# Sharing the copy of the expert tables into the joined DRAM table between the sync queue and the Pool queue

A Trainium2 kernel in raw Bass, reviewed for correctness before it was run.

## The reference

~~~python
import math
import jax, jax.numpy as jnp
from jax import lax
import numpy as np
D_MODEL = 1024
BATCH = 1
SEQ = 512
DEPTH = 1
SSM_WIDTH = D_MODEL // 2
SSM_GROUP = 16
SSM_GROUPS = SSM_WIDTH // SSM_GROUP
SSM_STATE = 64
DT_MIN = 1e-3
DT_MAX = 1e-1
MLA_HEADS = 8
MLA_NOPE = 64
MLA_ROPE = 32
MLA_V = 64
MLA_Q_LORA = 384
MLA_KV_LORA = 256
ROPE_THETA = 10000.0
Q_BLOCK = 128
N_BRANCHES = 2
IN_SPLITS = [SSM_WIDTH,
             SSM_WIDTH + MLA_Q_LORA,
             SSM_WIDTH + MLA_Q_LORA + MLA_KV_LORA,
             SSM_WIDTH + MLA_Q_LORA + MLA_KV_LORA + MLA_ROPE]
IN_WIDTH = SSM_WIDTH + MLA_Q_LORA + MLA_KV_LORA + MLA_ROPE + N_BRANCHES * D_MODEL
MEM_TOKENS = 256
MEM_HEADS = 4
MEM_HEAD_DIM = D_MODEL // MEM_HEADS
PEER_HEADS = 8
PEER_N_KEYS = 128
PEER_EXPERTS = PEER_N_KEYS * PEER_N_KEYS
PEER_KEY_DIM = 256
PEER_HALF = PEER_KEY_DIM // 2
PEER_TOPK = 16
PEER_TOKEN_BLOCK = 128
NORM_EPS = 1e-6
kernel_name = "hybrid_s5_mla_peer_encoder"
def rms_norm(x, g):
    xf = x.astype(jnp.float32)
    y = xf * lax.rsqrt(jnp.mean(xf * xf, axis=-1, keepdims=True) + NORM_EPS)
    return (y * g.astype(jnp.float32)).astype(x.dtype)
def rope_tables(positions):
    inv_freq = 1.0 / (ROPE_THETA ** (jnp.arange(0, MLA_ROPE, 2, dtype=jnp.float32) / MLA_ROPE))
    ang = positions.astype(jnp.float32)[..., None] * inv_freq
    return jnp.cos(ang), jnp.sin(ang)
def apply_rope(t, cos, sin):
    t1, t2 = jnp.split(t, 2, axis=-1)
    cos = cos.astype(t.dtype)
    sin = sin.astype(t.dtype)
    return jnp.concatenate([t1 * cos - t2 * sin, t2 * cos + t1 * sin], axis=-1)
def _complex_linear_combine(left, right):
    ar1, ai1, br1, bi1 = left
    ar2, ai2, br2, bi2 = right
    ar = ar2 * ar1 - ai2 * ai1
    ai = ar2 * ai1 + ai2 * ar1
    br = ar2 * br1 - ai2 * bi1 + br2
    bi = ar2 * bi1 + ai2 * br1 + bi2
    return (ar, ai, br, bi)
def s5_direction(u, lam_re, lam_im, log_dt, b_re, b_im, c_re, c_im, reverse):
    f32 = jnp.float32
    lam_re = lam_re.astype(f32); lam_im = lam_im.astype(f32)
    dt = jnp.exp(log_dt.astype(f32))[:, None]
    mag = jnp.exp(lam_re * dt)
    ar = mag * jnp.cos(lam_im * dt)
    ai = mag * jnp.sin(lam_im * dt)
    nr = ar - 1.0
    den = lam_re * lam_re + lam_im * lam_im
    fr = (nr * lam_re + ai * lam_im) / den
    fi = (ai * lam_re - nr * lam_im) / den
    b_re = b_re.astype(f32); b_im = b_im.astype(f32)
    bb_re = fr[..., None] * b_re - fi[..., None] * b_im
    bb_im = fr[..., None] * b_im + fi[..., None] * b_re
    bu_re = jnp.einsum('blgc,gpc->blgp', u, bb_re)
    bu_im = jnp.einsum('blgc,gpc->blgp', u, bb_im)
    L = u.shape[1]
    a_re = jnp.broadcast_to(ar[None, None], (1, L) + ar.shape)
    a_im = jnp.broadcast_to(ai[None, None], (1, L) + ai.shape)
    _, _, s_re, s_im = lax.associative_scan(
        _complex_linear_combine, (a_re, a_im, bu_re, bu_im), reverse=reverse, axis=1)
    return (jnp.einsum('blgp,gcp->blgc', s_re, c_re.astype(f32))
            - jnp.einsum('blgp,gcp->blgc', s_im, c_im.astype(f32)))
def mla_attention(q_nope, q_rope, k_nope, k_rope, v):
    Bsz, L, H, _ = q_nope.shape
    nb = L // Q_BLOCK
    scale = (MLA_NOPE + MLA_ROPE) ** -0.5
    def to_blocks(t):
        return jnp.moveaxis(t.reshape((Bsz, nb, Q_BLOCK) + t.shape[2:]), 1, 0)
    def block(qs):
        qn, qr = qs
        s = (jnp.einsum('bqhd,bkhd->bhqk', qn, k_nope, preferred_element_type=jnp.float32)
             + jnp.einsum('bqhr,bkr->bhqk', qr, k_rope, preferred_element_type=jnp.float32)) * scale
        p = jax.nn.softmax(s, axis=-1).astype(v.dtype)
        return jnp.einsum('bhqk,bkhd->bqhd', p, v)
    o = lax.map(block, (to_blocks(q_nope), to_blocks(q_rope)))
    return jnp.moveaxis(o, 0, 1).reshape(Bsz, L, H * MLA_V)
def mixer_block(xn, cos, sin, w_in, b_gate, lam_re, lam_im, log_dt, b_re, b_im, c_re, c_im,
                d_skip, w_ssm_glu, g_q_lora, w_uq, g_kv_lora, w_ukv, w_mla_o, w_out):
    Bsz, L, _ = xn.shape
    proj = xn @ w_in
    u_ssm, c_q, c_kv, k_rope, gate_logits = jnp.split(proj, IN_SPLITS, axis=-1)
    u = u_ssm.reshape(Bsz, L, SSM_GROUPS, SSM_GROUP).astype(jnp.float32)
    y = (s5_direction(u, lam_re[0], lam_im[0], log_dt[0], b_re[0], b_im[0], c_re[0], c_im[0], False)
         + s5_direction(u, lam_re[1], lam_im[1], log_dt[1], b_re[1], b_im[1], c_re[1], c_im[1], True))
    y = y.reshape(Bsz, L, SSM_WIDTH) + d_skip.astype(jnp.float32) * u_ssm.astype(jnp.float32)
    y = jax.nn.gelu(y).astype(xn.dtype)
    glu_val, glu_gate = jnp.split(y @ w_ssm_glu, 2, axis=-1)
    branch_ssm = glu_val * jax.nn.sigmoid(glu_gate)
    c_q = rms_norm(c_q, g_q_lora)
    q = (c_q @ w_uq).reshape(Bsz, L, MLA_HEADS, MLA_NOPE + MLA_ROPE)
    q_nope = q[..., :MLA_NOPE]
    q_rope = apply_rope(q[..., MLA_NOPE:], cos[:, :, None], sin[:, :, None])
    c_kv = rms_norm(c_kv, g_kv_lora)
    kv = (c_kv @ w_ukv).reshape(Bsz, L, MLA_HEADS, MLA_NOPE + MLA_V)
    k_nope = kv[..., :MLA_NOPE]
    v = kv[..., MLA_NOPE:]
    k_rope = apply_rope(k_rope, cos, sin)
    branch_mla = mla_attention(q_nope, q_rope, k_nope, k_rope, v) @ w_mla_o
    gates = jax.nn.sigmoid((gate_logits + b_gate).astype(jnp.float32)).astype(xn.dtype)
    g_ssm, g_mla = jnp.split(gates, N_BRANCHES, axis=-1)
    return (g_ssm * branch_ssm + g_mla * branch_mla) @ w_out
def memory_cross_attention(hn, memn, w_q, w_kv, w_o):
    Bsz, L, _ = hn.shape
    M = memn.shape[1]
    q = (hn @ w_q).reshape(Bsz, L, MEM_HEADS, MEM_HEAD_DIM)
    k, v = jnp.split(memn @ w_kv, 2, axis=-1)
    k = k.reshape(Bsz, M, MEM_HEADS, MEM_HEAD_DIM)
    v = v.reshape(Bsz, M, MEM_HEADS, MEM_HEAD_DIM)
    s = jnp.einsum('blhd,bmhd->bhlm', q, k, preferred_element_type=jnp.float32) * (MEM_HEAD_DIM ** -0.5)
    p = jax.nn.softmax(s, axis=-1).astype(v.dtype)
    o = jnp.einsum('bhlm,bmhd->blhd', p, v).reshape(Bsz, L, D_MODEL)
    return o @ w_o
def peer_ffn(hn, w_q, sub_keys, u_emb, v_emb):
    Bsz, L, D = hn.shape
    tokens = hn.reshape(-1, PEER_TOKEN_BLOCK, D)
    def block(xc):
        T = xc.shape[0]
        q = (xc @ w_q).reshape(T, PEER_HEADS, 2, PEER_HALF)
        s = jnp.einsum('thsd,hsnd->thsn', q, sub_keys, preferred_element_type=jnp.float32)
        s1, i1 = lax.top_k(s[:, :, 0], PEER_TOPK)
        s2, i2 = lax.top_k(s[:, :, 1], PEER_TOPK)
        cand_s = (s1[..., :, None] + s2[..., None, :]).reshape(T, PEER_HEADS, PEER_TOPK * PEER_TOPK)
        cand_i = (i1[..., :, None] * PEER_N_KEYS + i2[..., None, :]).reshape(T, PEER_HEADS, PEER_TOPK * PEER_TOPK)
        top_s, pos = lax.top_k(cand_s, PEER_TOPK)
        idx = jnp.take_along_axis(cand_i, pos, axis=-1)
        gate = jax.nn.softmax(top_s, axis=-1)
        u = jnp.take(u_emb, idx, axis=0)
        act = jax.nn.gelu(jnp.einsum('thkd,td->thk', u, xc).astype(jnp.float32))
        vv = jnp.take(v_emb, idx, axis=0)
        return jnp.einsum('thk,thkd->td', (gate * act).astype(vv.dtype), vv)
    return lax.map(block, tokens).reshape(Bsz, L, D)
def setup_inputs(seed: int = 0) -> dict:
    key = jax.random.key(seed)
    ks = iter(jax.random.split(key, 48))
    def nrm(shape, std):
        return std * jax.random.normal(next(ks), shape, jnp.float32)
    def gain(shape):
        return 1.0 + nrm(shape, 0.02)
    G, P, Cg = SSM_GROUPS, SSM_STATE, SSM_GROUP
    x = nrm((BATCH, SEQ, D_MODEL), 1.0)
    mem = nrm((BATCH, MEM_TOKENS, D_MODEL), 1.0)
    positions = jnp.broadcast_to(jnp.arange(SEQ, dtype=jnp.int32)[None, :], (BATCH, SEQ))
    g_mix = gain((DEPTH, D_MODEL))
    w_in = nrm((DEPTH, D_MODEL, IN_WIDTH), D_MODEL ** -0.5)
    b_gate = nrm((DEPTH, N_BRANCHES * D_MODEL), 0.02)
    ssm_lam_re = -0.5 + nrm((DEPTH, 2, G, P), 0.01)
    ssm_lam_im = math.pi * jnp.arange(P, dtype=jnp.float32) + nrm((DEPTH, 2, G, P), 0.01)
    ssm_log_dt = jax.random.uniform(next(ks), (DEPTH, 2, G), jnp.float32,
                                    math.log(DT_MIN), math.log(DT_MAX))
    ssm_b_re = nrm((DEPTH, 2, G, P, Cg), (2 * Cg) ** -0.5)
    ssm_b_im = nrm((DEPTH, 2, G, P, Cg), (2 * Cg) ** -0.5)
    ssm_c_re = nrm((DEPTH, 2, G, Cg, P), P ** -0.5)
    ssm_c_im = nrm((DEPTH, 2, G, Cg, P), P ** -0.5)
    ssm_d = nrm((DEPTH, SSM_WIDTH), 1.0)
    w_ssm_glu = nrm((DEPTH, SSM_WIDTH, 2 * D_MODEL), SSM_WIDTH ** -0.5)
    g_q_lora = gain((DEPTH, MLA_Q_LORA))
    w_uq = nrm((DEPTH, MLA_Q_LORA, MLA_HEADS * (MLA_NOPE + MLA_ROPE)), MLA_Q_LORA ** -0.5)
    g_kv_lora = gain((DEPTH, MLA_KV_LORA))
    w_ukv = nrm((DEPTH, MLA_KV_LORA, MLA_HEADS * (MLA_NOPE + MLA_V)), MLA_KV_LORA ** -0.5)
    w_mla_o = nrm((DEPTH, MLA_HEADS * MLA_V, D_MODEL), (MLA_HEADS * MLA_V) ** -0.5)
    w_out = nrm((DEPTH, D_MODEL, D_MODEL), D_MODEL ** -0.5)
    g_mem_q = gain((DEPTH, D_MODEL))
    g_mem_kv = gain((DEPTH, D_MODEL))
    w_mem_q = nrm((DEPTH, D_MODEL, D_MODEL), D_MODEL ** -0.5)
    w_mem_kv = nrm((DEPTH, D_MODEL, 2 * D_MODEL), D_MODEL ** -0.5)
    w_mem_o = nrm((DEPTH, D_MODEL, D_MODEL), D_MODEL ** -0.5)
    g_peer = gain((DEPTH, D_MODEL))
    w_peer_q = nrm((DEPTH, D_MODEL, PEER_HEADS * PEER_KEY_DIM), D_MODEL ** -0.5)
    peer_sub_keys = nrm((DEPTH, PEER_HEADS, 2, PEER_N_KEYS, PEER_HALF), PEER_HALF ** -0.5)
    peer_u = nrm((DEPTH, PEER_EXPERTS, D_MODEL), D_MODEL ** -0.5)
    peer_v = nrm((DEPTH, PEER_EXPERTS, D_MODEL), PEER_HEADS ** -0.5)
    g_final = gain((D_MODEL,))
    return {"x": x, "mem": mem, "positions": positions, "g_mix": g_mix, "w_in": w_in,
            "b_gate": b_gate, "ssm_lam_re": ssm_lam_re, "ssm_lam_im": ssm_lam_im,
            "ssm_log_dt": ssm_log_dt, "ssm_b_re": ssm_b_re, "ssm_b_im": ssm_b_im,
            "ssm_c_re": ssm_c_re, "ssm_c_im": ssm_c_im, "ssm_d": ssm_d, "w_ssm_glu": w_ssm_glu,
            "g_q_lora": g_q_lora, "w_uq": w_uq, "g_kv_lora": g_kv_lora, "w_ukv": w_ukv,
            "w_mla_o": w_mla_o, "w_out": w_out, "g_mem_q": g_mem_q, "g_mem_kv": g_mem_kv,
            "w_mem_q": w_mem_q, "w_mem_kv": w_mem_kv, "w_mem_o": w_mem_o, "g_peer": g_peer,
            "w_peer_q": w_peer_q, "peer_sub_keys": peer_sub_keys, "peer_u": peer_u,
            "peer_v": peer_v, "g_final": g_final}
def reference(x, mem, positions, g_mix, w_in, b_gate, ssm_lam_re, ssm_lam_im, ssm_log_dt,
              ssm_b_re, ssm_b_im, ssm_c_re, ssm_c_im, ssm_d, w_ssm_glu, g_q_lora, w_uq,
              g_kv_lora, w_ukv, w_mla_o, w_out, g_mem_q, g_mem_kv, w_mem_q, w_mem_kv, w_mem_o,
              g_peer, w_peer_q, peer_sub_keys, peer_u, peer_v, g_final):
    cos, sin = rope_tables(positions)
    h = x
    for l in range(DEPTH):
        h = h + mixer_block(rms_norm(h, g_mix[l]), cos, sin, w_in[l], b_gate[l],
                            ssm_lam_re[l], ssm_lam_im[l], ssm_log_dt[l], ssm_b_re[l], ssm_b_im[l],
                            ssm_c_re[l], ssm_c_im[l], ssm_d[l], w_ssm_glu[l], g_q_lora[l], w_uq[l],
                            g_kv_lora[l], w_ukv[l], w_mla_o[l], w_out[l])
        h = h + memory_cross_attention(rms_norm(h, g_mem_q[l]), rms_norm(mem, g_mem_kv[l]),
                                       w_mem_q[l], w_mem_kv[l], w_mem_o[l])
        h = h + peer_ffn(rms_norm(h, g_peer[l]), w_peer_q[l], peer_sub_keys[l], peer_u[l], peer_v[l])
    return rms_norm(h, g_final)
_drawn_inputs = setup_inputs
def setup_inputs(seed=0):
    import zlib
    import numpy as np
    out = dict(_drawn_inputs(seed))
    spreads = {}
    factors = {'g_mix': 4.445,
     'b_gate': 8.0,
     'ssm_lam_re': 64.0,
     'g_q_lora': 8.0,
     'g_kv_lora': 7.101,
     'g_mem_q': 6.92,
     'g_mem_kv': 5.505,
     'g_final': 7.659,
     'g_peer': 8.0}
    for name, (base, spread) in spreads.items():
        noise = np.random.default_rng([zlib.crc32(name.encode()), seed]).standard_normal(out[name].shape)
        drawn = base * np.exp(spread * noise) if base else spread * noise
        out[name] = __import__('jax').numpy.asarray(drawn.astype(out[name].dtype))
    for name, factor in factors.items():
        out[name] = (out[name] * factor).astype(out[name].dtype)
    return out
~~~

## The kernel before

This version passed the check below.

Parts that the change does not touch are left out, as marked.

~~~python
import math
from contextlib import ExitStack
import numpy as np
import concourse.bass as bass
import concourse.mybir as mybir
F32 = mybir.dt.float32
F32R = mybir.dt.float32r
I32 = mybir.dt.int32
U32 = mybir.dt.uint32
ALU = mybir.AluOpType
ACT = mybir.ActivationFunctionType
AX = mybir.AxisListType
P = 128
T, D = 512, 1024
NT, KD = T // P, D // P
EPS = 1e-6
SW, G, CG = 512, 32, 16
CH = P // CG
M = T // CH
LAGS = 2 * CH - 1
GB = 8
NB = G // GB
NH, NOPE, ROPE, HV = 8, 64, 32, 64
QL, KVL = 384, 256
QD = NOPE + ROPE
MT, MH, MD = 256, 4, 256
PH, NK, KH, TOPK = 8, 128, 128, 16
NHS = 2 * PH
NG = NT * PH
VEC = {}
_at = 0
for _n, _w in (("g_mix", 8), ("g_mem_q", 8), ("g_mem_kv", 8), ("g_peer", 8), ("b_gate", 16),
               ("g_q_lora", 3), ("g_kv_lora", 2)):
    VEC[_n] = (_at, _w)
    _at += _w
NVEC = _at
C_ID, C_IOTA, C_ROPE = 0, P, P + 16
NCONST = C_ROPE + 4
NEG = -3.0e38
TWO_PI = 2 * math.pi
PI_HI = 6.28125
PI_MID = round((TWO_PI - PI_HI) * 2 ** 20) / 2 ** 20
PI_LO = TWO_PI - PI_HI - PI_MID
ROUND = 1.5 * 2 ** 23
PI_CLAMP = 3.1415925
SLOTS = 3
TOPK_STEPS = 25
SLAB = 2048
RING = 12
DRING = 16
COPY_ROWS = 256
def host_constants():
    c = np.zeros((P, NCONST), np.float32)
    c[:, C_ID:C_ID + P] = np.eye(P, dtype=np.float32)
    c[:, C_IOTA:C_IOTA + 16] = np.arange(16, dtype=np.float32)
    freq = 1.0 / (np.float32(10000.0) ** (np.arange(0, ROPE, 2, dtype=np.float32) / np.float32(ROPE)))
    c[:, C_ROPE] = freq.astype(np.float32)[np.arange(P) % 16]
    cos_rows = slice(64, 96)
    c[cos_rows, C_ROPE + 1] = 0.25
    c[cos_rows, C_ROPE + 2] = math.pi / 2
    c[:, C_ROPE + 3] = 1.0
    c[96:112, C_ROPE + 3] = -1.0
    return c
LATENT_JOBS = [(("cq", 0), 0, 0), (("cq", 1), 0, 128), (("cq", 2), 1, 0),
               (("ckv", 0), 1, 128), (("ckv", 1), 2, 0), (("kr",), 2, 128)]
def psum_jobs():
    j = [("par",), ("vec",)]
    j += [("xT", k) for k in range(KD)] + [("C", 0), ("C", 1)]
    j += [("u", q) for q in range(4)]
    j += [("uT", q) for q in range(G // 4)]
    def latents(n):
        return [key for key, _, _ in LATENT_JOBS[2 * n:2 * n + 2]]
    def prep(b):
        return [("bT", b, r, s) for r in range(2) for s in range(2)] + [("D", b, s) for s in range(NB)]
    j += latents(0) + prep(0) + [("X", 0, 0), ("X", 0, 1)]
    for b in range(NB):
        if b + 1 < NB:
            j += latents(b + 1) + prep(b + 1) + [("X", b + 1, 0), ("X", b + 1, 1)]
        else:
            j += [("kvn",), ("qn",)]
        j += [("Y", b)]
    j += [("yt", q) for q in range(G // 4)] + [("yT", f) for f in range(4)]
    j += [("V", kt) for kt in range(NT)] + [("Q", 0), ("K", 0)]
    for i in range(NH * NT + 3):
        h, qt = divmod(i, NT)
# ... lines 86 to 112 left out
    for i in range(2 * KD - 4, MH * NT + 3):
        j += attend(i)
    j += [("mo", 0, n) for n in range(4)]
    j += [("mo", 1, 0), ("p0", 0, 0), ("p0", 0, 1), ("mo", 1, 1), ("q0", 0), ("s0", 0)]
    j += [("mo", 1, 2), ("mo", 1, 3), ("mo", 2, 0), ("mo", 3, 0)]
    j += [("p0", 1, 0), ("p0", 1, 1), ("mo", 2, 1), ("q0", 1), ("s0", 1)]
    j += [("mo", 3, 1), ("mo", 2, 3), ("mo", 3, 3), ("mo", 2, 2), ("mo", 3, 2)]
    j += [("pT", k) for k in range(KD)]
    return j
# ... lines 122 to 131 left out
def slab_plan():
# ... lines 133 to 135 left out
    for i in range(KD):
        s.append((("gates", i), ("split", "gm", i)))
        s.append((("mix", i), ("split", "mla", i)))
    for kind in ("out", "mk", "mv"):
        s += [((kind, n), ("split", kind, n)) for n in range(4)]
    s += [(("mq", n), ("split", "mq", 2 * n + 1)) for n in range(4)]
    s += [(("mo", n), ("mo", 3, n)) for n in range(2)]
    s.append((("pq", 0), ("pT", KD - 1)))
    return s
def rows(w, lo, hi):
    return w[:, lo:hi].rearrange("(k p) n -> p k n", p=P)
def encoder_layer(nc, x, mem, positions, g_mix, w_in, b_gate, ssm_lam_re, ssm_lam_im, ssm_log_dt,
                  ssm_b_re, ssm_b_im, ssm_c_re, ssm_c_im, ssm_d, w_ssm_glu, g_q_lora, w_uq,
                  g_kv_lora, w_ukv, w_mla_o, w_out, g_mem_q, g_mem_kv, w_mem_q, w_mem_kv, w_mem_o,
                  g_peer, w_peer_q, peer_sub_keys, peer_u, peer_v, g_final, consts, out):
    ctx = ExitStack()
    with ctx:
        def sb(name, *shape, dt=F32):
            return ctx.enter_context(nc.sbuf_tensor(name, list(shape), dt))
        def sem(name):
            return ctx.enter_context(nc.semaphore(name))
# ... lines 157 to 163 left out
        H = sb("H", P, NT, D)
        def shared(name, n, alias):
            with nc.sbuf_tensor(name, [P, n], F32) as plain:
# ... lines 167 to 170 left out
        FT = FTm[:, :].rearrange("p (k t) -> p k t", k=KD)
# ... lines 172 to 184 left out
        U = reg(0, G, M)
        cqT, ckvT = reg(2048, 3, T), reg(3584, 2, T)
        VB = [reg(4608, GB, CH, CG), reg(5632, GB, CH, CG)]
        bb = [reg(6656, G, CG), reg(7168, G, CG)]
        Cc = [reg(7680, G, CG), reg(8192, G, CG)]
        EXT = [reg(8704, GB, LAGS, CG), reg(10624, GB, LAGS, CG)]
        Wtmp = reg(27456, NB, CH, CG)
        BT = [reg(12544, GB, P), reg(13568, GB, P)]
# ... lines 193 to 195 left out
        Z = [reg(18688, GB * M), reg(19200, GB * M)]
# ... lines 197 to 207 left out
        dtrow = reg(28096, 2, parts=G)
        Wst = [[m[:, at + 1024 * r:at + 1024 * (r + 1)].rearrange("p (g j c) -> p g j c", g=GB, j=CH)
                for r in range(2)] for m, at in ((Hf, 0), (Hf, 2048), (WS, 0), (WS, 2048))]
        ustage = XN[:, 0:2048].rearrange("p (g q c) -> p g q c", g=G, q=4)
        lags = XN[0:CG, 0:GB * LAGS * CG].rearrange("p (g l c) -> p g l c", g=GB, l=LAGS)
# ... lines 213 to 217 left out
        V = reg(7680, NT, NH * HV)
        OTs = [reg(9728, 4, T, base=Rr), reg(26368, 4, T, base=Rr)]
        posb = reg(11776, T).bitcast(I32)
        TAB = reg(12288, T)
        tA, tB, tC = reg(12800, T), reg(13312, T), reg(13824, T)
        QT = [reg(14336, T), reg(14848, T)]
        KT = [reg(at, T) for at in (15360, 15872, 24576, 25088)]
        Pm = [reg(16384, T), reg(16896, T)]
        PT = [reg(17408, NT, T), reg(19456, NT, T)]
# ... lines 227 to 241 left out
        keyraw = reg(18944, NHS, KH)
        keysT = reg(20992, NHS, NK)
        qhs = [reg(0, T), reg(512, T)]
        qh2 = reg(0, 2, T)
        SC = reg(1024, NT, 2, NK)
        diag = [reg((2048 if i < 8 else 18432) + P * i, P) for i in range(DRING)]
        gprow = reg(23040, D)
        gfrow = reg(24064, D)
        prod = reg(25088, D)
        sc1, cand1 = reg(26112, NK), reg(26368, TOPK * TOPK)
        cand = reg(26624, TOPK * TOPK)
        eq = reg(26880, 2 * TOPK, TOPK)
        tv = reg(27392, 2, TOPK)
        ti = reg(27424, 2, TOPK).bitcast(U32)
        tif = reg(27456, 2, TOPK)
        cv = reg(27488, TOPK)
        cpos = reg(27504, TOPK).bitcast(U32)
        cpp = reg(27520, 2 * TOPK).bitcast(U32)
        cpf = reg(27552, 2 * TOPK)
        isel = reg(27584, 2 * TOPK)
        nmx, esum, rinv = reg(27616, 1), reg(27617, 1), reg(27618, 1)
        ex = reg(27632, TOPK)
        idx = [reg(27648 + TOPK * i, TOPK).bitcast(U32) for i in range(NT)]
        gate = [reg(27712 + TOPK * i, TOPK) for i in range(NT)]
        wgt = reg(27776, TOPK)
        act_row = reg(27792, TOPK)
        gel = reg(27808, TOPK)
        junk = reg(17408, D)
        junk1, junk2 = reg(24064, D), held[:, :]
        ps = [ctx.enter_context(nc.psum_tensor(f"bank{i}", [P, 512], F32)) for i in range(8)]
        filled = [sem(f"filled{i}") for i in range(8)]
        drained = [sem(f"drained{i}") for i in range(8)]
        slab_in = [sem(f"slab_in{i}") for i in range(SLOTS)]
        ld_uv = [sem(f"ld_uv{i}") for i in range(RING)]
        uv_in = [sem(f"uv_in{n}") for n in range(2)]
        d_cst, d_vec, d_par, d_ssm = [sem(n) for n in ("d_cst", "d_vec", "d_par", "d_ssm")]
        d_x = [sem(f"d_x{t}") for t in range(NT)]
        d_res, d_wuq, d_pos, d_mem, d_key = [sem(n) for n in ("d_res", "d_wuq", "d_pos", "d_mem", "d_key")]
        d_grow, d_frow, d_out, d_within = sem("d_grow"), sem("d_frow"), sem("d_out"), sem("d_within")
        d_late = [sem(f"d_late{i}") for i in range(2)]
        c_dve, c_act, c_pool, c_loop = [sem(n) for n in ("c_dve", "c_act", "c_pool", "c_loop")]
        sq_done, var_done, std_done, xn_done = [sem(n) for n in ("sq_done", "var_done", "std_done", "xn_done")]
        ones_set, zeros_set, par_rows = [sem(n) for n in ("ones_set", "zeros_set", "par_rows")]
        args_done, trig_done, table_done = [sem(n) for n in ("args_done", "trig_done", "table_done")]
        vb_done, ext_done, w_done, s_done, yg_done, pow_done = [
            sem(n) for n in ("vb_done", "ext_done", "w_done", "s_done", "yg_done", "pow_done")]
        decay_set, scanned = sem("decay_set"), sem("scanned")
        lat_sq, lat_var, lat_std, lat_done = [sem(n) for n in ("lat_sq", "lat_var", "lat_std", "lat_done")]
        rope_arg, rope_sin, kr_done, qk_done = [sem(n) for n in ("rope_arg", "rope_sin", "kr_done", "qk_done")]
        negmax, p_done = sem("negmax"), sem("p_done")
        mix_done = sem("mix_done")
        x_hi, f_hi, f_lo = sem("x_hi"), sem("f_hi"), sem("f_lo")
        w_hi, w_lo = sem("w_hi"), sem("w_lo")
        mnegmax, mp_done = sem("mnegmax"), sem("mp_done")
        qw_in, q_filled, q_copied, s_filled, s_copied = [
            sem(n) for n in ("qw_in", "q_filled", "q_copied", "s_filled", "s_copied")]
        idx_ready, gates_neg, gates_exp = [sem(n) for n in ("idx_ready", "gates_neg", "gates_exp")]
        dots, gate_ready, diag_done, v_summed = [
            sem(n) for n in ("dots", "gate_ready", "diag_done", "v_summed")]
        acc_taken, final_done = sem("acc_taken"), sem("final_done")
        xg_done = sem("xg_done")
        jobs = psum_jobs()
        tail = jobs.index(("mo", 0, 0))
        place, uses = {}, [0] * 8
        for i, k in enumerate(jobs):
            b = i % 8 if i < tail else 2 + (i - tail) % 6
            place[k] = (b, uses[b])
            uses[b] += 1
# ... lines 310 to 323 left out
        def await_drained(eng, key):
            b, n = place[key]
            eng.wait_ge(drained[b], n + 1)
        plan = slab_plan()
        slab_no = {k: i for i, (k, _) in enumerate(plan)}
        def slab(key, *shape):
            s = (slab_no[key] % SLOTS) * SLAB
            n = int(np.prod(shape))
            return slabs[:, s:s + n].rearrange("p (k n) -> p k n", k=shape[0])
        def slab_parts(key):
# ... lines 334 to 339 left out
            if kind == "c":
# ... lines 341 to 344 left out
                for i in range(2):
                    at = 128 + 64 * i
                    parts += [(s[:, :, at:at + 32], rows(w_in, kr, kr + 32)),
                              (s[:, :, at + 32:at + 48], rows(w_in, kr + 16, kr + 32)),
                              (s[:, :, at + 48:at + 64], rows(w_in, kr, kr + 16))]
                return parts
            if kind == "ukv":
                s = slab(key, 2, 1024)
                w = w_ukv.rearrange("(k p) (h c n) -> p k c h n", p=P, c=2, n=NOPE)
                return [(s[:, k, 512 * c:512 * c + 512].rearrange("p (h n) -> p h n", h=NH), w[:, k, c])
                        for k in range(2) for c in range(2)]
            if kind == "mix":
                lo = P * key[1]
                s = slab(key, 4, 3 * P)
                return [(s[:, :, 0:P], rows(w_ssm_glu, lo, lo + P)),
                        (s[:, :, P:2 * P], rows(w_ssm_glu, D + lo, D + lo + P)),
                        (s[:, :, 2 * P:3 * P], rows(w_mla_o, lo, lo + P))]
            if kind == "gates":
                lo = SW + QL + KVL + ROPE + 128 * key[1]
                s = slab(key, 8, 256)
                return [(s[:, :, 0:128], rows(w_in, lo, lo + 128)),
                        (s[:, :, 128:256], rows(w_in, lo + D, lo + D + 128))]
            w, lo = {"out": (w_out, 0), "mk": (w_mem_kv, 0), "mv": (w_mem_kv, D), "mq": (w_mem_q, 0),
                     "mo": (w_mem_o, 0), "pq": (w_peer_q, 0)}[kind]
            lo += 256 * key[1]
            return [(slab(key, 8, 256), rows(w, lo, lo + 256))]
        slab_need, had = [], [0] * SLOTS
        for n, (key, _) in enumerate(plan):
            had[n % SLOTS] += 16 * len(slab_parts(key))
            slab_need.append(had[n % SLOTS])
# ... lines 375 to 377 left out
        units = split_units()
        unit_no = {k: i for i, (k, _, _) in enumerate(units)}
        def unit(key):
            kind, i = key
            whole = units[unit_no[key]][2]
            if kind in ("glu", "mla"):
                src = slab(("mix", i), 4, 3 * P)[:, :, 0:2 * P] if kind == "glu" else slab(("mix", i), 4, 3 * P)[:, :, 2 * P:]
            elif kind in ("gs", "gm"):
                src = slab(("gates", i), 8, 256)[:, :, P * (kind == "gm"):P * (kind == "gm") + P]
            elif kind == "mq":
                src = slab(("mq", i // 2), 8, 256)[:, :, P * (i % 2):P * (i % 2) + P]
            else:
                src = slab((kind, i), 8, 256)
            n = int(np.prod(src.shape[1:]))
            no = unit_no[key]
            if whole:
                base, at, step = (FTr, WSr)[no % 2], 0, SLAB
            else:
                base, at, step = WSr, SLAB * (no % 2), SLAB // 2
            return src, [base[:, at + step * q:at + step * q + n].rearrange("p (k n) -> p k n", k=src.shape[1])
                         for q in range(2)]
        def unit_slab(key):
            kind, i = key
            return {"glu": ("mix", i), "mla": ("mix", i), "gs": ("gates", i), "gm": ("gates", i),
                    "mq": ("mq", i // 2)}.get(kind, key)
        def await_place(eng, no):
            key, _, whole = units[no]
# ... lines 405 to 410 left out
            elif no >= 2:
                await_full(eng, units[no - 2][1][-1])
        qw = slab(("pq", 0), 8, 256)
        UV = nc.dram_tensor("uv_rows", [NK * NK, 2 * D], F32, kind="Internal").ap()
        rings = [WS[:, 2 * D * i:2 * D * i + 2 * D] for i in range(2)] + \
            [reg(at, 2 * D) for at in (7168, 9216, 11264, 13312, 15360, 17408)]
        for n in range(2):
            at = SLAB * (slab_no[("mo", n)] % SLOTS)
            rings.append(slabs[:, at:at + 2 * D])
        rings += [reg(at, 2 * D) for at in (3072, 5120)]
        assert len(rings) == RING
        block = ctx.enter_context(nc.Block())
        @block.sync
        def _(sp):
            sp.dma_start(cst[:, :], consts).then_inc(d_cst, 16)
            for i, w in enumerate((ssm_lam_re, ssm_lam_im)):
                sp.dma_start(parrow[i].rearrange("g (d p) -> g d p", d=2),
                             w[0].rearrange("d g p -> g d p")).then_inc(d_par, 16)
# ... lines 429 to 432 left out
            for name, w in (("g_mix", g_mix), ("g_mem_q", g_mem_q), ("g_mem_kv", g_mem_kv),
# ... lines 434 to 436 left out
                sp.dma_start(vecrow[lo:lo + n, :], w[0].rearrange("(k p) -> k p", p=P)).then_inc(d_vec, 16)
            copied = [0]
            def copy_rows(blocks):
                for _ in range(blocks):
                    at, n = COPY_ROWS * (copied[0] // 2), copied[0] % 2
                    copied[0] += 1
                    sp.dma_start(UV[at:at + COPY_ROWS, D * n:D * n + D],
                                 (peer_u, peer_v)[n][at:at + COPY_ROWS, :]).then_inc(uv_in[n], 16)
            def load_slab(n):
                key = plan[n][0]
                if n >= SLOTS:
                    last = plan[n - SLOTS][1]
                    if last[0] == "split":
                        sp.wait_ge(w_lo, unit_no[last[1:]] + 1)
                    else:
                        await_full(sp, last)
                for dst, src in slab_parts(key):
                    sp.dma_start(dst, src).then_inc(slab_in[n % SLOTS], 16)
            for n in range(SLOTS):
                load_slab(n)
            copy_rows(6)
            for n in range(SLOTS, 5):
                load_slab(n)
            copy_rows(5)
            for q in range(NB):
                await_drained(sp, ("D", q, NB - 1))
                if q:
                    await_full(sp, ("Y", q - 1))
                for s in range(CH):
                    sp.dma_start(DTm[CG * s:CG * s + CG, :, :],
                                 lags[:, :, CH - 1 - s:2 * CH - 1 - s, :].rearrange("p g l c -> p g (l c)")
                                 ).then_inc(d_within, 16)
                if q == 0:
                    load_slab(5)
                copy_rows((9, 7, 6, 4)[q])
            await_full(sp, ("Y", NB - 1))
            for k in range(3):
                src = w_uq[P * k:P * k + P, :].rearrange("p (h n) -> p h n", h=NH)
                sp.dma_start(wuq[:, k, :, 0:QD], src).then_inc(d_wuq, 16)
                sp.dma_start(wuq[:, k, :, QD:QD + 16], src[:, :, NOPE + 16:QD]).then_inc(d_wuq, 16)
                sp.dma_start(wuq[:, k, :, QD + 16:P], src[:, :, NOPE:NOPE + 16]).then_inc(d_wuq, 16)
            sp.dma_start(posb, positions[0].partition_broadcast(P)).then_inc(d_pos, 16)
            sp.dma_start(H[:, :, :], x[0].rearrange("(t p) d -> p t d", p=P)).then_inc(d_res, 16)
            def behind(key):
                kind, i = key
                if kind == "gates":
                    return 0 if i == 0 else 2
                if kind == "mix":
                    return {0: 21, 1: 10}.get(i, 1)
                return {"mo": 4 * i, "pq": 4}.get(kind, 1)
            for n in range(6, len(plan)):
                if plan[n][0] == ("mk", 0):
                    sp.wait_ge(mix_done, KD)
                    sp.dma_start(memx, mem[0].rearrange("(t p) d -> p t d", p=P)).then_inc(d_mem, 16)
                    sp.dma_start(keyraw, peer_sub_keys[0].rearrange("h s n d -> n (h s) d")).then_inc(d_key, 16)
                if plan[n][0] == ("mo", 1):
                    await_full(sp, ("Vm", 3))
                    sp.dma_start(gprow, g_peer[0].partition_broadcast(P)).then_inc(d_grow, 16)
                    await_full(sp, ("hT", KD - 1))
                    sp.dma_start(mo_late[0], rows(w_mem_o, 512, 768)).then_inc(d_late[0], 16)
                load_slab(n)
                copy_rows(behind(plan[n][0]))
            await_full(sp, ("Qm", KD - 1))
            sp.dma_start(mo_late[1], rows(w_mem_o, 768, 1024)).then_inc(d_late[1], 16)
            copy_rows(2 * (NK * NK // COPY_ROWS) - copied[0])
            await_full(sp, ("mo", 1, 3))
            sp.wait_ge(sq_done, 6)
            sp.dma_start(gfrow, g_final.partition_broadcast(P)).then_inc(d_frow, 16)
            for h in range(1, PH):
                sp.wait_ge(q_filled, h * 2)
                sp.dma_start(qw, rows(w_peer_q, h * 256, h * 256 + 256)).then_inc(qw_in, 16)
            for t in range(NT):
                sp.wait_ge(final_done, t + 1)
                sp.dma_start(out[0, P * t:P * t + P, :], xn[:, t, :]).then_inc(d_out, 16)
            sp.wait_ge(d_out, 16 * NT)
        NORMS = (NT, 2, NT, NT, NT)
        before = [sum(NORMS[:k]) for k in range(6)]
        PARTS = [(0, (0, 1, 2, 3)), (1, (0, 1)), (2, (0, 1)), (2, (2, 3)), (3, (0,)), (3, (1,)), (3, (2, 3))]
        def sumsq(k, t):
            return stat[:, 16 * k + t:16 * k + t + 1]
        @block.scalar
        def _(act):
            own = [0]
            def settle(ins):
                own[0] += 1
                ins.then_inc(c_act, 1)
                act.wait_ge(c_act, own[0])
            def copy_out(key, dst, src, scale=1.0):
                act.activation(dst, src, ACT.Copy, scale=scale).then_inc(empty(key), 1)
            def squares(part, src, scratch, kind=None):
                k, tiles = PARTS[part]
                for t in tiles:
                    if part == 0:
                        act.wait_ge(d_x[t], 16)
                    if kind:
                        for n in range(4):
                            await_drained(act, kind(n, t))
                    settle(act.activation(scratch, src[:, t, :], ACT.Square, accum_out=sumsq(k, t)))
# ... lines 535 to 547 left out
            def features(name, key, dst, width, parts=False):
                for k in range(KD):
                    b = await_full(act, (key, k))
                    c = VEC[name][0] + k
                    (high if parts else copy_out)((key, k), dst[:, k, :], b[:, 0:width], scale=vec[:, c:c + 1])
            act.wait_ge(d_par, 64)
            settle(act.activation(dtrow, dtrow, ACT.Exp))
# ... lines 555 to 580 left out
            def latent(key):
                dst = krT if key == ("kr",) else (cqT if key[0] == "cq" else ckvT)[:, key[1], :]
                b = await_full(act, key)
                copy_out(key, dst, b[:, :])
            def windows(q):
                act.wait_ge(w_done, q + 1)
                act.wait_ge(zeros_set, 1)
                if q:
                    await_full(act, ("D", q - 1, NB - 1))
                for r, c in enumerate((Cc[0], negC)):
                    w = Wst[q][r]
                    act.activation(EXT[r][:, :, CH - 1, :], c[:, GB * q:GB * q + GB, :], ACT.Copy).then_inc(ext_done, 1)
# ... lines 593 to 625 left out
            for q in range(NB):
                if q + 1 < NB:
# ... lines 628 to 631 left out
                    decays(q + 1)
                else:
                    for m in range(3):
                        act.activation(latsq[:, m, :], cqT[:, m, :], ACT.Square).then_inc(lat_sq, 1)
# ... lines 636 to 705 left out
            for i in range(KD):
                s = mixtmp[i % 2]
                if i >= 2:
                    act.wait_ge(mix_done, i - 1)
                for n, kind in enumerate(("gs", "gm")):
                    b = await_full(act, (kind, i))
                    c = VEC["b_gate"][0] + KD * n + i
# ... lines 713 to 831 left out
            weigh(0, 3)
            await_full(act, ("mo", 3, 2))
            weigh(0, 4)
            squares(6, H, junk2, lambda n, t: ("mo", t, n))
# ... lines 836 to 848 left out
        def _(dve):
# ... lines 850 to 1178 left out
            for i in range(2 * KD - 4, MH * NT + 3):
                attend(i)
            def mem_out(*pieces):
                for t, n in pieces:
                    b = await_full(dve, ("mo", t, n))
                    h = H[:, t, 256 * n:256 * n + 256]
                    dve.tensor_tensor(h, b[:, 0:256], h, ALU.add).then_inc(empty(("mo", t, n)), 1)
            def normal_tiles(part, *tiles):
                for t in tiles:
                    for n in range(4):
                        await_drained(dve, ("mo", t, n))
                normalise(part, H, xn)
            mem_out((0, 0), (0, 1), (0, 2), (0, 3))
# ... lines 1192 to 1353 left out
        def _(pe):
            def turn(key, pieces):
                b = take(pe, key)
                for dst, src in pieces(b):
# ... lines 1358 to 1390 left out
            for q in range(4):
                product(("u", q), lambda b: [
                    (b[:, 256 * n:256 * n + 256],
                     [(by_step[k][:, q, :], slab(("u", n), 8, 256)[:, k, :]) for k in range(KD)])
                    for n in range(2)], None if q else lambda k: await_drained(pe, ("xT", k)))
            for q in range(4):
                await_drained(pe, ("u", q))
            for q in range(G // 4):
                turn(("uT", q), lambda b: [
                    (b[0:64, columns(g)], ustage[:, 4 * q + g, :, :].rearrange("p q c -> p (q c)")) for g in range(4)])
            def latent(key, s, at):
                await_slab(pe, ("c", s))
                w = slab(("c", s), 8, 256)
# ... lines 1404 to 1463 left out
            pe.wait_ge(lat_done, 5)
            pe.wait_ge(d_wuq, 16 * 9)
            def head_in(h):
                product(("Q", h), lambda b: [(b[:, :], [(wuq[:, k, h, :], cqT[:, k, :]) for k in range(3)])])
# ... lines 1468 to 1528 left out
            for n in range(4):
                pe.wait_ge(w_lo, unit_no[("mk", n)] + 1)
                w = unit(("mk", n))[1]
                product(("Km", n), lambda b: [
                    (b[:, 256 * m:256 * m + 256], three(lambda a, k: w[a][:, k, columns(m)],
                                                        lambda a, k: memTs[a][:, k, :])(KD, n == 0))
                    for m in range(2)], None if n else lambda k: await_drained(pe, ("mT", k)))
            for n in range(4):
                pe.wait_ge(w_lo, unit_no[("mv", n)] + 1)
# ... lines 1538 to 1548 left out
            def memory_query(m):
                pe.wait_ge(w_lo, unit_no[("mq", m)] + 1)
                w = unit(("mq", m))[1]
                product(("Qm", m), lambda b: [(b[:, :], three(lambda a, k: w[a][:, k, :],
                                                              lambda a, k: hTs[a][:, k, :])(KD, m == 0))],
                        None if m else lambda k: await_drained(pe, ("hT", k)))
            def attend(i):
                h, qt = divmod(i, NT)
# ... lines 1557 to 1582 left out
            def mem_out(t, n):
                if n < 2:
                    await_slab(pe, ("mo", n))
                else:
                    pe.wait_ge(d_late[n - 2], 16)
                w = slab(("mo", n), 8, 256) if n < 2 else mo_late[n - 2]
                product(("mo", t, n), lambda b: [(b[:, 0:256], [(OmT[t][:, k, :], w[:, k, :]) for k in range(KD)])],
                        (lambda k: await_drained(pe, ("Om", k // 2, k % 2))) if (t, n) == (0, 0) else None)
            def early_turns(t):
                pe.wait_ge(xn_done, before[3] + 1 + t)
# ... lines 1593 to 1615 left out
            for q in range(4):
                await_drained(pe, ("keyT", q))
            await_slab(pe, ("pq", 0))
            early_query(0)
            mem_out(1, 2)
# ... lines 1621 to 1638 left out
            def queries(h, s, first=False, ks=range(KD)):
                if s == 0 and ks[0] == 0 and not first:
                    pe.wait_ge(qw_in, h * 16)
                cols = slice(2 * P if first else 0, T)
                for k in ks:
                    ins = pe.matmul(ps[4 + s][:, cols], qw[:, k, columns(s)], FT[:, k, cols],
# ... lines 1645 to 1647 left out
            def scores(h, s, first=False):
                pe.wait_ge(q_copied, h * 2 + (s + 1))
                if not first:
                    pe.wait_ge(s_copied, h)
                for t in range(2 if first else 0, NT):
                    keys = keysT[:, h * 2 + s, :]
                    ins = pe.matmul(ps[6 + s][:, columns(t)], qhs[s][:, columns(t)], keys, start=True, stop=True)
                ins.then_inc(s_filled, 1)
            def head(h, first=False, last=False):
                for t in range(1 if first else 0, NT):
                    g = h * NT + t
                    ahead = t < 2 and not last
# ... lines 1660 to 1686 left out
        def _(pool):
            own = [0]
            def step(ins):
                own[0] += 1
                ins.then_inc(c_pool, 1)
                pool.wait_ge(c_pool, own[0])
            def tt(out, a, b, op):
                step(pool.tensor_tensor(out, a, b, op))
            pool.memset(ones[:, :], 1.0).then_inc(ones_set, 1)
            for r, w in enumerate((ssm_c_re, ssm_c_im)):
                for d in range(2):
                    pool.dma_start(Craw[r][:, :, 64 * d:64 * d + 64],
                                 w[0, d].rearrange("(b g) c p -> (g c) b p", b=NB)).then_inc(d_ssm, 16)
            for r, w in enumerate((ssm_b_re, ssm_b_im)):
                for d in range(2):
                    pool.dma_start(bb[r][64 * d:64 * d + 64, :, :],
                                 w[0, d].rearrange("g p c -> p g c")).then_inc(d_ssm, 16)
            step(pool.memset(mask, 1.0))
            step(pool.memset(mask[:, 0:1], 0.0))
            for r in range(2):
                step(pool.memset(EXT[r], 0.0))
                step(pool.memset(Sst[r], 0.0))
            pool.sem_inc(zeros_set, 1)
            pool.wait_ge(trig_done, 3)
            one, two = (sm[:, 14, :], sm[:, 15, :]), (sm[:, 66, :], sm[:, 72, :])
            step(pool.tensor_copy(one[0], sm[:, 7, :]))
            step(pool.tensor_copy(one[1], sm[:, 8, :]))
            def square(dst, src):
                t0, t1 = sm[:, 13, :], sm[:, 95, :]
# ... lines 1716 to 1724 left out
            for n in range(5):
                square(levels[n + 1], levels[n])
            await_full(pool, ("xT", KD - 1))
            step(pool.memset(Tre[:, :, 0:1], 1.0))
            step(pool.memset(Tim[:, :, 0:1], 0.0))
            def table_level(n):
                w = 1 << n
                tmp = [WS[:, 1024 * i:1024 * i + G * w].rearrange("p (g m) -> p g m", g=G) for i in range(2)]
                lr, li = (levels[n][r].unsqueeze(2).to_broadcast([P, G, w]) for r in range(2))
                tr, tim = Tre[:, :, 0:w], Tim[:, :, 0:w]
                tt(tmp[0], tr, lr, ALU.mult)
                tt(tmp[1], tim, li, ALU.mult)
                tt(Tre[:, :, w:2 * w], tmp[0], tmp[1], ALU.subtract)
                tt(tmp[0], tr, li, ALU.mult)
                tt(tmp[1], tim, lr, ALU.mult)
                tt(Tim[:, :, w:2 * w], tmp[0], tmp[1], ALU.add)
            def output_matrices(q):
                for half in range(2):
                    lo = GB * q + NB * half
                    gs, ws = slice(lo, lo + NB), slice(NB * half, NB * half + NB)
                    pr, pi = (sm[:, 50 + 8 * r:58 + 8 * r, gs].rearrange("p k g -> p g k").unsqueeze(3)
                              .to_broadcast([P, NB, CH, CG]) for r in range(2))
                    cr, ci = (c[:, gs, :].unsqueeze(2).to_broadcast([P, NB, CH, CG]) for c in (Cc[0], negC))
                    wre, wim = (w[:, ws] for w in Wst[q])
                    tt(wre, pr, cr, ALU.mult)
                    tt(Wtmp, pi, ci, ALU.mult)
                    tt(wre, wre, Wtmp, ALU.add)
                    tt(wim, pr, ci, ALU.mult)
                    tt(Wtmp, pi, cr, ALU.mult)
                    tt(wim, wim, Wtmp, ALU.subtract)
                pool.sem_inc(w_done, 1)
            for n in range(5):
                table_level(n)
            pool.wait_ge(pow_done, 1)
            output_matrices(0)
            table_level(5)
            pool.sem_inc(table_done, 1)
            for q in range(1, NB):
                output_matrices(q)
            def row(g, t, s):
                i = g * TOPK + s
                if i >= RING:
                    pool.wait_ge(v_summed, i - (RING - 1))
                pool.indirect_dma_start(out=rings[i % RING], out_offset=None, in_=UV,
                                        in_offset=bass.IndirectOffsetOnAxis(ap=idx[t][:, s:s + 1], axis=0)
                                        ).then_inc(ld_uv[i % RING], 16)
            for n in range(2):
                pool.wait_ge(uv_in[n], 16 * (NK * NK // COPY_ROWS))
            for g in range(NG):
                pool.wait_ge(idx_ready, g + 1)
                for s in range(TOPK):
                    if g == 0 and s in (8, 9):
                        await_full(pool, ("mo", 3, s - 8))
                    if g == 0 and s == 10:
                        await_full(pool, ("mo", 3, 3))
                    row(g, g % NT, s)
NAMES = ["x", "mem", "positions", "g_mix", "w_in", "b_gate", "ssm_lam_re", "ssm_lam_im", "ssm_log_dt",
         "ssm_b_re", "ssm_b_im", "ssm_c_re", "ssm_c_im", "ssm_d", "w_ssm_glu", "g_q_lora", "w_uq",
         "g_kv_lora", "w_ukv", "w_mla_o", "w_out", "g_mem_q", "g_mem_kv", "w_mem_q", "w_mem_kv",
         "w_mem_o", "g_peer", "w_peer_q", "peer_sub_keys", "peer_u", "peer_v", "g_final"]
WEIGHTS = {"w_in", "w_ssm_glu", "w_uq", "w_ukv", "w_mla_o", "w_out", "w_mem_q", "w_mem_kv", "w_mem_o",
           "w_peer_q", "peer_u", "peer_v"}
def kernel(**inputs):
    import concourse.bacc as bacc
    from concourse.bass_utils import run_bass_kernel_spmd
    nc = bacc.Bacc("TRN2", target_bir_lowering=False, num_devices=1)
    arrays = {n: np.ascontiguousarray(inputs[n]) for n in NAMES}
    for n in WEIGHTS:
        arrays[n] = arrays[n].reshape(arrays[n].shape[1:])
    arrays["consts"] = host_constants()
    args = [nc.dram_tensor(f"in_{n}", a.shape, mybir.dt.from_np(a.dtype), kind="ExternalInput").ap()
            for n, a in arrays.items()]
    out = nc.dram_tensor("out_0", (1, T, D), F32, kind="ExternalOutput").ap()
    encoder_layer(nc, *args, out)
    r = run_bass_kernel_spmd(nc, [{f"in_{n}": a for n, a in arrays.items()}], core_ids=[0])
    return r.results[0]["out_0"]
~~~

## The change

The kernel joins `peer_u` and `peer_v` row by row in the DRAM table `UV`, so that one indirect gather brings both halves of an expert. The sync engine used to issue all 128 blocks of this copy, threaded between its weight loads. It now issues only the first 38, and Pool copies the remaining rows in pieces of 512 once its scan tables are built and the `w_uq` load has landed. Pool keeps about two pieces in flight, and both shares must land before the first gather.

~~~diff
--- before.py
+++ after.py
@@ -48,8 +48,10 @@
 SLAB = 2048
 RING = 12
 DRING = 16
 COPY_ROWS = 256
+SYNC_BLOCKS = 38
+POOL_ROWS = 512
 def host_constants():
     c = np.zeros((P, NCONST), np.float32)
     c[:, C_ID:C_ID + P] = np.eye(P, dtype=np.float32)
     c[:, C_IOTA:C_IOTA + 16] = np.arange(16, dtype=np.float32)
@@ -272,8 +274,9 @@
         filled = [sem(f"filled{i}") for i in range(8)]
         drained = [sem(f"drained{i}") for i in range(8)]
         slab_in = [sem(f"slab_in{i}") for i in range(SLOTS)]
         ld_uv = [sem(f"ld_uv{i}") for i in range(RING)]
+        uv_rest = sem("uv_rest")
         uv_in = [sem(f"uv_in{n}") for n in range(2)]
         d_cst, d_vec, d_par, d_ssm = [sem(n) for n in ("d_cst", "d_vec", "d_par", "d_ssm")]
         d_x = [sem(f"d_x{t}") for t in range(NT)]
         d_res, d_wuq, d_pos, d_mem, d_key = [sem(n) for n in ("d_res", "d_wuq", "d_pos", "d_mem", "d_key")]
@@ -467,24 +470,17 @@
                                  lags[:, :, CH - 1 - s:2 * CH - 1 - s, :].rearrange("p g l c -> p g (l c)")
                                  ).then_inc(d_within, 16)
                 if q == 0:
                     load_slab(5)
-                copy_rows((9, 7, 6, 4)[q])
+                copy_rows((9, 7, 6, 5)[q])
             await_full(sp, ("Y", NB - 1))
             for k in range(3):
                 src = w_uq[P * k:P * k + P, :].rearrange("p (h n) -> p h n", h=NH)
                 sp.dma_start(wuq[:, k, :, 0:QD], src).then_inc(d_wuq, 16)
                 sp.dma_start(wuq[:, k, :, QD:QD + 16], src[:, :, NOPE + 16:QD]).then_inc(d_wuq, 16)
                 sp.dma_start(wuq[:, k, :, QD + 16:P], src[:, :, NOPE:NOPE + 16]).then_inc(d_wuq, 16)
             sp.dma_start(posb, positions[0].partition_broadcast(P)).then_inc(d_pos, 16)
             sp.dma_start(H[:, :, :], x[0].rearrange("(t p) d -> p t d", p=P)).then_inc(d_res, 16)
-            def behind(key):
-                kind, i = key
-                if kind == "gates":
-                    return 0 if i == 0 else 2
-                if kind == "mix":
-                    return {0: 21, 1: 10}.get(i, 1)
-                return {"mo": 4 * i, "pq": 4}.get(kind, 1)
             for n in range(6, len(plan)):
                 if plan[n][0] == ("mk", 0):
                     sp.wait_ge(mix_done, KD)
                     sp.dma_start(memx, mem[0].rearrange("(t p) d -> p t d", p=P)).then_inc(d_mem, 16)
@@ -494,12 +490,10 @@
                     sp.dma_start(gprow, g_peer[0].partition_broadcast(P)).then_inc(d_grow, 16)
                     await_full(sp, ("hT", KD - 1))
                     sp.dma_start(mo_late[0], rows(w_mem_o, 512, 768)).then_inc(d_late[0], 16)
                 load_slab(n)
-                copy_rows(behind(plan[n][0]))
             await_full(sp, ("Qm", KD - 1))
             sp.dma_start(mo_late[1], rows(w_mem_o, 768, 1024)).then_inc(d_late[1], 16)
-            copy_rows(2 * (NK * NK // COPY_ROWS) - copied[0])
             await_full(sp, ("mo", 1, 3))
             sp.wait_ge(sq_done, 6)
             sp.dma_start(gfrow, g_final.partition_broadcast(P)).then_inc(d_frow, 16)
             for h in range(1, PH):
@@ -1760,17 +1754,27 @@
             table_level(5)
             pool.sem_inc(table_done, 1)
             for q in range(1, NB):
                 output_matrices(q)
+            pool.wait_ge(d_wuq, 16 * 9)
+            pieces = 0
+            for at in range(COPY_ROWS * SYNC_BLOCKS // 2, NK * NK, POOL_ROWS):
+                rows_here = min(POOL_ROWS, NK * NK - at)
+                for n, table in enumerate((peer_u, peer_v)):
+                    if pieces >= 2:
+                        pool.wait_ge(uv_rest, 16 * (pieces - 1))
+                    pool.dma_start(UV[at:at + rows_here, D * n:D * n + D], table[at:at + rows_here, :]).then_inc(uv_rest, 16)
+                    pieces += 1
             def row(g, t, s):
                 i = g * TOPK + s
                 if i >= RING:
                     pool.wait_ge(v_summed, i - (RING - 1))
                 pool.indirect_dma_start(out=rings[i % RING], out_offset=None, in_=UV,
                                         in_offset=bass.IndirectOffsetOnAxis(ap=idx[t][:, s:s + 1], axis=0)
                                         ).then_inc(ld_uv[i % RING], 16)
             for n in range(2):
-                pool.wait_ge(uv_in[n], 16 * (NK * NK // COPY_ROWS))
+                pool.wait_ge(uv_in[n], 16 * SYNC_BLOCKS // 2)
+            pool.wait_ge(uv_rest, 16 * pieces)
             for g in range(NG):
                 pool.wait_ge(idx_ready, g + 1)
                 for s in range(TOPK):
                     if g == 0 and s in (8, 9):
~~~

## The check

The check is the build for the chip, then a run in the instruction-level simulator with its race detector on. The run must end, and the outputs must be finite and agree with the reference within bounds. The ways it can end:

A. it passes
B. a data race: two accesses to the same memory (SBUF, PSUM or DRAM) that nothing orders, a PSUM bank conflict among them
C. a semaphore race: a wait that different increments can meet, or an increment or clear that is not ordered with a wait and can change what the wait sees
D. deadlock or hang: instructions wait on each other for ever, whether the build finds the cycle, the simulator stops, or the run times out
E. NaN or inf turns up in an output or on the way
F. wrong values: finite, but they differ from the reference by more than the check allows
G. a read of memory that was never written or still holds another tile's data, or an access out of bounds
H. the build refuses the kernel: no space, an operand or instruction that the hardware rules do not allow, or a check of the builder such as low-precision accumulation
I. the chip stops the program with an error

## The review, before the run

**Coverage of the table.** The sync calls are `copy_rows(6)`, `copy_rows(5)` and `(9, 7, 6, 5)`, which sum to 38 blocks. They alternate between the two tables, so each gets 19 blocks, rows 0 to 4863. Pool starts at `COPY_ROWS * SYNC_BLOCKS // 2` = 4864 and goes to 16384 in steps of 512. That makes 22 full steps and one of 256 rows, held in bounds by `min(POOL_ROWS, NK * NK - at)`. With two tables, `pieces` ends at 46. There is no gap or overlap, and the column halves `D * n:D * n + D` are disjoint.

**UV writes against gathers.** The first gather follows `pool.wait_ge(uv_in[n], 16 * SYNC_BLOCKS // 2)`. The expression evaluates to 304 = 16 × 19, the whole of each sync semaphore. It also follows `pool.wait_ge(uv_rest, 16 * pieces)`, which is 736 and the whole of that semaphore. The gathers therefore read completed data, so wrong values or a DRAM data race are unlikely.

**Deadlock.** Pool now waits for `d_wuq` at 144, nine transfers that sync issues after `("Y", NB - 1)`. By then Pool has signalled `table_done` and every `w_done`, so nothing upstream of `Y` needs Pool's later code. Sync never waits for `uv_rest`. The shown slab loads lose only the copies between them, not a wait. No cycle appears.

**Build.** The Pool transfer is a plain float32 copy with 4 KiB runs, at most 512 rows. There is no cast or PSUM operand. One more semaphore stays below the 256 on the core, of which some are reserved. Descriptor space in Pool's ring is a small worry, but only about two pieces are in flight.

**The throttle, which deserves the least trust.**

`if pieces >= 2: pool.wait_ge(uv_rest, 16 * (pieces - 1))`

At `pieces` = 2, transfers 0 and 1 have both been issued, each adding 16 to `uv_rest`, with no wait between them. The wait asks for 16 while up to 32 can arrive. Transfer 0 alone can meet it, or transfer 1 alone, or a mixture of engine completions such as 9 from one and 7 from the other.

The same holds on later trips. At `pieces` = 3 the wait is for 32 with 48 issued. At `pieces` = 45 it is for 704 with 720 issued. The value never identifies which transfer finished.

Being on one queue does not settle the order. The Trainium skill's page on DMA says sixteen engines finish independently and each posts its own increment. It warns that two transfers in flight on one semaphore can satisfy a wait meant for the earlier one, and asks for one semaphore per in-flight slot.

The visible older code keeps to that rule:
- `ld_uv` has one semaphore per ring slot, `d_x` one per tile, `d_late` one per piece and `slab_in` one per slot.
- `qw_in` is shared, but each load waits on `q_filled`, which follows PE's wait for the previous load.
- `uv_in` takes many unordered increments, but only its final total is awaited.

`uv_rest` is the first visible semaphore awaited at a partial total with unordered increments outstanding.

The wait protects no bytes, since the pieces are disjoint and the final wait is a full total. The numbers would come out right. A detector that judges the wait itself would still report that different increments can meet it. The forecast could be wrong if the detector treats transfers on one Pool queue as completing in order. Two semaphores alternating by piece, each awaited at its own full count before reuse, would keep the depth and remove the ambiguity.

**Numerics, shapes, uninitialised reads.** Compute instructions are untouched, and every UV row is written before use.

Chances: A 22%, B 3%, C 68%, D 2%, E 0.5%, F 1%, G 1%, H 2%, I 0.5%.

Forecast: C

## The result

The version failed with a semaphore race.

~~~text
SemaphoreRace: Pool (I-14891) waits for semaphore $131 uv_rest >= 16, which can be met by Pool (I-14888) (incremented it to 16) and also by Pool (I-14889) (incremented it to 32): on hardware the wait may pass after either.
~~~

## The repair

A later version passed the same check. Against the failing version:

~~~diff
--- before.py
+++ after.py
@@ -269,19 +269,19 @@
         act_row = reg(27792, TOPK)
         gel = reg(27808, TOPK)
         junk = reg(17408, D)
         junk1, junk2 = reg(24064, D), held[:, :]
         ps = [ctx.enter_context(nc.psum_tensor(f"bank{i}", [P, 512], F32)) for i in range(8)]
         filled = [sem(f"filled{i}") for i in range(8)]
         drained = [sem(f"drained{i}") for i in range(8)]
         slab_in = [sem(f"slab_in{i}") for i in range(SLOTS)]
         ld_uv = [sem(f"ld_uv{i}") for i in range(RING)]
-        uv_rest = sem("uv_rest")
+        uv_rest = [sem(f"uv_rest{n}") for n in range(2)]
         uv_in = [sem(f"uv_in{n}") for n in range(2)]
         d_cst, d_vec, d_par, d_ssm = [sem(n) for n in ("d_cst", "d_vec", "d_par", "d_ssm")]
         d_x = [sem(f"d_x{t}") for t in range(NT)]
         d_res, d_wuq, d_pos, d_mem, d_key = [sem(n) for n in ("d_res", "d_wuq", "d_pos", "d_mem", "d_key")]
         d_grow, d_frow, d_out, d_within = sem("d_grow"), sem("d_frow"), sem("d_out"), sem("d_within")
         d_late = [sem(f"d_late{i}") for i in range(2)]
         c_dve, c_act, c_pool, c_loop = [sem(n) for n in ("c_dve", "c_act", "c_pool", "c_loop")]
         sq_done, var_done, std_done, xn_done = [sem(n) for n in ("sq_done", "var_done", "std_done", "xn_done")]
         ones_set, zeros_set, par_rows = [sem(n) for n in ("ones_set", "zeros_set", "par_rows")]
@@ -1755,31 +1755,32 @@
             pool.sem_inc(table_done, 1)
             for q in range(1, NB):
                 output_matrices(q)
             pool.wait_ge(d_wuq, 16 * 9)
             pieces = 0
             for at in range(COPY_ROWS * SYNC_BLOCKS // 2, NK * NK, POOL_ROWS):
                 rows_here = min(POOL_ROWS, NK * NK - at)
                 for n, table in enumerate((peer_u, peer_v)):
                     if pieces >= 2:
-                        pool.wait_ge(uv_rest, 16 * (pieces - 1))
-                    pool.dma_start(UV[at:at + rows_here, D * n:D * n + D], table[at:at + rows_here, :]).then_inc(uv_rest, 16)
+                        pool.wait_ge(uv_rest[pieces % 2], 16 * (pieces // 2))
+                    pool.dma_start(UV[at:at + rows_here, D * n:D * n + D], table[at:at + rows_here, :]).then_inc(uv_rest[pieces % 2], 16)
                     pieces += 1
             def row(g, t, s):
                 i = g * TOPK + s
                 if i >= RING:
                     pool.wait_ge(v_summed, i - (RING - 1))
                 pool.indirect_dma_start(out=rings[i % RING], out_offset=None, in_=UV,
                                         in_offset=bass.IndirectOffsetOnAxis(ap=idx[t][:, s:s + 1], axis=0)
                                         ).then_inc(ld_uv[i % RING], 16)
             for n in range(2):
                 pool.wait_ge(uv_in[n], 16 * SYNC_BLOCKS // 2)
-            pool.wait_ge(uv_rest, 16 * pieces)
+            for n in range(2):
+                pool.wait_ge(uv_rest[n], 16 * (pieces // 2))
             for g in range(NG):
                 pool.wait_ge(idx_ready, g + 1)
                 for s in range(TOPK):
                     if g == 0 and s in (8, 9):
                         await_full(pool, ("mo", 3, s - 8))
                     if g == 0 and s == 10:
                         await_full(pool, ("mo", 3, 3))
                     row(g, g % NT, s)
 NAMES = ["x", "mem", "positions", "g_mix", "w_in", "b_gate", "ssm_lam_re", "ssm_lam_im", "ssm_log_dt",
~~~

## Why

**The fault.** Pool's copy loop holds its depth at about two transfers with one semaphore:

`if pieces >= 2:`
`pool.wait_ge(uv_rest, 16 * (pieces - 1))`

Every transfer, from either table, ends in `.then_inc(uv_rest, 16)`. The first two transfers are issued with no wait between them, because the guard starts at `pieces` = 2.

**How the message comes about.** The value waited for is 16 × (`pieces` − 1), so a wait for 16 on `uv_rest` occurs once, at `pieces` = 2. That is the wait in the message, on the first row step's successor. In program order only two increments of `uv_rest` precede it: the first `peer_u` piece and the first `peer_v` piece. They must be I-14888 and I-14889.

In the simulated run one brought the semaphore to 16 and the other to 32. Nothing in the code orders their completions, so by the tool's account either could have been the one that brought it to 16. The tool reports this: "on hardware the wait may pass after either".

The same shape recurs on every later trip. At `pieces` = 3 the wait is for 32 with 48 issued, and at `pieces` = 45 it is for 704 with 720 issued. Each wait falls one transfer short of what has been issued, so none says which transfer finished. The message names only the first.

**The repair.** `uv_rest` becomes two semaphores, and both the increment and the wait use `uv_rest[pieces % 2]`. The wait is now for `16 * (pieces // 2)`.

At `pieces` = 2, semaphore 0 has received one transfer and the wait is for 16. At `pieces` = 3, semaphore 1 has received one and the wait is again for 16. At `pieces` = 45, semaphore 1 has received the 22 pieces 1, 3, …, 43, and the wait is for 352 = 16 × 22.

Each wait now equals everything issued on its semaphore so far. Only one set of increments can meet it, and at most one transfer per semaphore is outstanding.

The closing wait becomes `uv_rest[n]` at `16 * (pieces // 2)`. There are 46 pieces, 23 on each semaphore, so it asks for 368, the full total. It relies on an even count, which the inner loop over two tables guarantees.

This cures the fault. The wait now identifies the transfer it was meant for, and the depth of two is kept. Splitting the semaphore and changing the wait's value were both needed. The last wait changed only to follow the split.

**Not concerned.** `SYNC_BLOCKS`, `POOL_ROWS`, the 38 sync blocks, the removal of `behind`, and `pool.wait_ge(d_wuq, 16 * 9)` stand unchanged in the passing version. The old closing wait, `pool.wait_ge(uv_rest, 16 * pieces)`, was a full total of 736 and was unambiguous.

**Not settled.** The report does not show whether the two completions would really change places on hardware. It also does not show whether dropping the depth limit and keeping only the final full wait would have passed (not run).

## On a chip

By the code, the outputs would probably not suffer: the pieces write disjoint parts of `UV`, and the first gather follows a wait for the full 736. By the DMA page's account of independently finishing engines, the throttle itself would be loose, since 16 increments could arrive as a mixture with both transfers unfinished. No run on a chip is shown, and nothing shown settles whether a deeper backlog on the Pool queue would matter.

## The review in hindsight

The review was right. It compared the value awaited with the value issued at the throttle: "The wait asks for 16 while up to 32 can arrive." It repeated this at `pieces` = 3 and 45, and the message reports the first of these cases.

Two further steps kept the letter firm. It did not take one shared queue as an order between completions. It also separated the question of damage from the question of the check: the pieces are disjoint and the last wait is a full total, which speaks against wrong values from this wait but does not make the middle wait unambiguous.

Its comparison with `uv_in` was useful as well. Many unordered increments on one semaphore are harmless when only the full total is awaited. The remedy it proposed, two semaphores alternating by piece, is what the later version uses.

## What to carry to other kernels

Where a loop limits DMA depth by waiting on a running count, compare for each trip the value awaited with the total issued on that semaphore. If more has been issued than is awaited and the transfers are unordered, the wait does not say which one finished, even on one queue. Give each in-flight slot its own semaphore and wait for the slot's last transfer before issuing its next, so that each wait equals everything issued on it. A single wait for the final full total may keep a shared semaphore.
